# A change to a kernel

A Trainium2 kernel in raw Bass. Each change is traced through the code before it is run; then its result is given, and at the end why.

## The inputs

From the reference program:

~~~python
D_MODEL = 1024
BATCH = 1
SEQ = 256
DEPTH = 1
N_BRANCH = 4
BRANCH_W = D_MODEL // 2
DN_HEADS = 4
DN_DK = BRANCH_W // DN_HEADS
DN_DV = BRANCH_W // DN_HEADS
DN_CHUNK = 64
CONV_W = 4
GM_GROUPS = 4
GM_CH = BRANCH_W // GM_GROUPS
GM_CHUNK = 128
SW_HEADS = 8
SW_KV_HEADS = 2
SW_HD = BRANCH_W // SW_HEADS
SW_WINDOW = 128
SW_BLOCK = 128
MEM_LEN = 256
XM_HEADS = 4
XM_HD = BRANCH_W // XM_HEADS
EPS = 1e-6
NEG_INF = -1e30
IN_SPLITS = [
    3 * BRANCH_W,
    BRANCH_W,
    DN_HEADS,
    DN_HEADS,
    2 * BRANCH_W,
    BRANCH_W,
    SW_HEADS * SW_HD,
    SW_KV_HEADS * SW_HD,
    SW_KV_HEADS * SW_HD,
    BRANCH_W,
    XM_HEADS * XM_HD,
    BRANCH_W,
    N_BRANCH * D_MODEL,
]
D_IN = sum(IN_SPLITS)
DEPTH_2 = 2
N_MIXERS = 2
RMS_EPS = 1e-6
FFN_HIDDEN = 2816
Q_BLOCK = 128
NEG = -1e30
MLA_HEADS = 16
MLA_Q_LORA = 384
MLA_KV_LORA = 256
MLA_NOPE = 64
MLA_ROPE = 32
MLA_V = 64
ROPE_THETA = 10000.0
NSA_HEADS = 16
NSA_GROUPS = 4
NSA_QK = 64
NSA_V = 64
def setup_inputs(seed=0):
    out = dict(first_inputs(seed))
    for name, value in second_inputs(seed + 1).items():
        if name != "x":
            out[name + "_2"] = value
    return out
def setup_inputs(seed=0):
    import zlib
    import numpy as np
    out = dict(_drawn_inputs(seed))
    spreads = {}
    factors = {'norm_mem': 5.956,
     'sinks': 6.086,
     'ffn_norm_a_2': 8.0,
     'mix_norm_2': 8.0,
     'ffn_norm_b_2': 8.0,
     'final_norm_2': 32.648,
     'mla_q_norm_2': 8.0,
     'mla_kv_norm_2': 8.0,
     'nsa_cmp_pos_k_2': 22.44,
     'nsa_cmp_pos_v_2': 30.912,
     'rel_bias_2': 4.884}
    for name, (base, spread) in spreads.items():
        noise = np.random.default_rng([zlib.crc32(name.encode()), seed]).standard_normal(out[name].shape)
        drawn = base * np.exp(spread * noise) if base else spread * noise
        out[name] = __import__('jax').numpy.asarray(drawn.astype(out[name].dtype))
    for name, factor in factors.items():
        out[name] = (out[name] * factor).astype(out[name].dtype)
    return out
~~~

## The kernel

This version passes the check below. Parts that the changes do not touch are left out, as marked.

~~~python
import numpy as np
from contextlib import ExitStack
import concourse.bass as bass
from concourse import mybir
F32 = mybir.dt.float32
F32R = mybir.dt.float32r
ALU = mybir.AluOpType
ACT = mybir.ActivationFunctionType
AX = mybir.AxisListType
P = 128
S = 256
TT = S // P
D = 1024
KC = D // P
TW = 2048
CW = TW // KC
SLOTS = 3
EPS = 1e-6
# ... lines 19 to 21 left out
BW = 512
NBR = 4
DN_H = 4
# ... lines 25 to 27 left out
NSA_H, NSA_G, NSA_D = 16, 4, 64
NSA_R = NSA_H // NSA_G
CMP_L, CMP_ST = 32, 16
NCMP = (S - CMP_L) // CMP_ST + 1
BUCKETS = 32
PAIRS = TT * DN_H
# ... lines 34 to 40 left out
        for half in range(2):
# ... lines 42 to 56 left out
PLAN = plan()
USED = {"ba": KC * P, "ng": KC * P, "uq0": 1536, "uq1": 1536, "uq2": 1536, "uq3": 1536}
TILE = {n: i for i, n in enumerate(PLAN)}
NT = len(PLAN)
# ... lines 61 to 75 left out
LEVELS = 7
# ... lines 77 to 97 left out
    half = MLA_R // 2
# ... lines 99 to 104 left out
    level = np.zeros((P, LEVELS, P), np.float32)
# ... lines 106 to 137 left out
    stream = np.zeros((NT, P, TW), np.float32)
# ... lines 139 to 170 left out
    last = np.concatenate([win_m[:, 512:640], np.zeros((D, 64), np.float32), rope, rope[:, 16:],
                           rope[:, :16]], axis=1)
# ... lines 173 to 196 left out
    con, level, hot = constants()
    tok = lambda v: v[0].reshape(TT, P, D).transpose(1, 0, 2)
    blk = lambda w: w[0].reshape(CMP_L // 2, P, P).transpose(1, 0, 2).reshape(P, TW)
    pos = lambda p: p[0].reshape(CMP_L // 2, P).T
# ... lines 201 to 213 left out
def build(nc, A, out):
    ctx = ExitStack()
    with ctx:
# ... lines 217 to 220 left out
        raw = [sb(f"raw{i}", [P, TW]) for i in range(SLOTS)]
        high = [sb(f"high{i}", [P, TW], F32R) for i in range(SLOTS)]
        low = [sb(f"low{i}", [P, TW], F32R) for i in range(SLOTS)]
        x = sb("x", [P, TT, D])
        xs = sb("xs", [P, TT, D])
        nt = sb("nt", [P, 2, KC, S], F32R)
        nth, ntl = nt[:, 0], nt[:, 1]
# ... lines 228 to 231 left out
        SCR = 14336
# ... lines 233 to 235 left out
        scr = sb("scr", [P, SCR])
# ... lines 237 to 242 left out
        ps = [ctx.enter_context(nc.psum_tensor(f"ps{i}", [P, 512], F32)) for i in range(4)]
# ... lines 244 to 256 left out
        ident, upto, before, ones = (c_(n, P) for n in ("ident", "upto", "before", "ones"))
        causal, window = c_("causal", 256), c_("window", 256)
        used_small = [0]
        def tiny(w):
            used_small[0] += w
            assert used_small[0] <= 1000
            return small[:, used_small[0] - w:used_small[0]]
# ... lines 264 to 274 left out
        gm = carve(scr, [("u", 1024), ("z", 1024), ("v", 1024), ("w", 512), ("wt", 512), ("sq", 1024)], 2048)
# ... lines 276 to 289 left out
        nl = carve(late, [("w1", 4096), ("y", 2048), ("vc", 1024)])
        nt_ = carve(late, [("hot", 512), ("tbl", 16), ("line", 512)], 4096)
        sems = {}
        def s_(name):
            if name not in sems:
                sems[name] = ctx.enter_context(nc.semaphore(name))
            return sems[name]
        raw_here = [s_(f"raw_here{i}") for i in range(SLOTS)]
        w_high, w_low, w_used = s_("w_high"), s_("w_low"), s_("w_used")
# ... lines 299 to 303 left out
        def split_high(act, t, i=None):
            act.wait_ge(raw_here[t % SLOTS], val(16 * (t // SLOTS + 1), by(i, 16)))
            if t >= SLOTS:
                act.wait_ge(w_used, val(t - SLOTS + 1, by(i, SLOTS)))
            n = TW if i is not None else USED.get(PLAN[t], TW)
            nc.scalar.activation(high[t % SLOTS][:, 0:n], raw[t % SLOTS][:, 0:n], ACT.Copy).then_inc(w_high, 1)
        def split_low(dve, t, i=None):
            dve.wait_ge(w_high, val(t + 1, by(i, SLOTS)))
            n = TW if i is not None else USED.get(PLAN[t], TW)
            nc.vector.tensor_tensor(low[t % SLOTS][:, 0:n], raw[t % SLOTS][:, 0:n],
                                    high[t % SLOTS][:, 0:n].bitcast(F32), ALU.subtract).then_inc(w_low, 1)
        def plain_free(name):
            return UNIT[name] // 2
        def bank_of(name):
            return 4 + UNIT[name] % 2
        class Chain:
# ... lines 320 to 324 left out
            def link(self, ins):
                self.mark(ins)
                self.eng.wait_ge(self.sem, self.n)
            def join(self):
                self.eng.wait_ge(self.sem, self.n)
# ... lines 330 to 336 stand in the diff
            "mly": (as3(ml["y"], TT), 8, None) + NTY,
            "nsy": (as3(nl["y"], TT), 8, None) + NTY,
        }
        turn_at, n_ = {}, 0
# ... lines 341 to 343 left out
        turned, turn_high, turn_low = s_("turned"), s_("turn_high"), s_("turn_low")
        def turn_banks(name):
            n = TURNS[name][1]
            return [(b, turn_at[name] + b + 1, range(2 * b, min(2 * b + 2, n))) for b in range((n + 1) // 2)]
        def pe_turn(pe, name, waits={}):
            src = TURNS[name][0]
            for b, count, chunks in turn_banks(name):
                if b in waits:
                    pe.wait_ge(*waits[b])
                for c in chunks:
                    for t in range(TT):
# ... lines 355 to 363 stand in the diff
                    last = nc.scalar.activation(high_[:, 2 * b:2 * b + n, :], r3(ps[b][:, 0:256 * n], n), ACT.Copy)
                else:
                    for c in chunks:
                        at = 256 * (c - 2 * b)
# ... lines 368 to 376 stand in the diff
                    last = nc.vector.tensor_tensor(low_[:, 2 * b:2 * b + n, :], r3(ps[b][:, 0:256 * n], n),
                                                   high_[:, 2 * b:2 * b + n, :].bitcast(F32), ALU.subtract)
                else:
                    for c in chunks:
                        at = 256 * (c - 2 * b)
                        last = nc.vector.scalar_tensor_tensor(
                            out=low_[:, c, :], in0=ps[b][:, at:at + 256], scalar=vcol(gain, c),
                            in1=high_[:, c, :].bitcast(F32), op0=ALU.mult, op1=ALU.subtract)
                last.then_inc(turn_low, 1)
        def turn_done(name):
            return turn_at[name] + len(turn_banks(name))
        x_ready = s_("x_ready")
# ... lines 389 to 391 left out
        PARTS = 4
        def updated(name, part=PARTS - 1):
            return PARTS * UPDATES.index(name) + part + 1
# ... lines 395 to 401 stand in the diff
        norm_ss = {n: tiny(TT) for n in NORMS}
        norm_ms = {n: tiny(TT) for n in NORMS}
        norm_rs = {n: tiny(TT) for n in NORMS}
        half_rs = {n: tiny(TT) for n in LATE}
# ... lines 406 to 412 stand in the diff
            src = norm_src.get(name, x)
            for t in tiles:
                if name == "mem":
                    act.wait_ge(mem_here[t], 16)
                if name == "pre":
                    act.wait_ge(x_here, 16)
                if name in NORM_OF:
# ... lines 420 to 428 stand in the diff
                pool.wait_ge(norm_mean, TT * n + t + 1)
                nc.gpsimd.tensor_tensor(norm_rs[name][:, t:t + 1], norm_ms[name][:, t:t + 1], power[:, 0:1],
# ... lines 431 to 447 stand in the diff
                pe.wait_ge(norm_scaled, TT * n + t + 1)
# ... lines 449 to 454 left out
        LATE_GAIN = {"f0": "fa0", "mx0": "mx0", "f1": "fb0", "f2": "fa1", "mx1": "mx1", "f3": "fb1"}
        late_turned, late_high, late_low, late_diag, late_spread, late_root = (
# ... lines 457 to 466 left out
        def pe_late_turn(pe, name, t, chunks, part):
            pe.wait_ge(x_ready, updated(NORM_OF[name], part))
            for c in chunks:
                ins = nc.tensor.transpose(late_bank(name, c)[:, P * t:P * t + P], x[:, t, P * c:P * c + P], ident)
                if t == TT - 1 and c % 2:
                    ins.then_inc(late_turned, 1)
# ... lines 473 to 482 left out
        def dve_late_turn(dve, name, chunks):
            for c in chunks:
                dve.wait_ge(late_high, pair_at(name, c))
                nc.vector.scalar_tensor_tensor(out=ntl[:, c, :], in0=late_bank(name, c), scalar=vcol(LATE_GAIN[name], c),
                                               in1=nth[:, c, :].bitcast(F32), op0=ALU.mult,
                                               op1=ALU.subtract).then_inc(late_low, 1)
# ... lines 489 to 512 left out
        def split_product(out_, stat, mov, first, last):
            nc.tensor.matmul(out_, stat[0], mov[0], start=first, stop=False, skip_group_check=True)
            nc.tensor.matmul(out_, stat[0], mov[1], start=False, stop=False, skip_group_check=True)
            return nc.tensor.matmul(out_, stat[1], mov[0], start=False, stop=last, skip_group_check=True)
        def slot(t, k, w):
            return [h[t % SLOTS][:, 0:k * w].rearrange("p (k w) -> p k w", k=k) for h in (high, low)]
# ... lines 519 to 526 left out
        def by_feature(out_, wt, col, act_, ks, k0=0, pe=None, after=None):
# ... lines 528 to 540 left out
        def by_token(out_, wt, col, n, act_, ks, t, k0=0, pe=None, after=None):
# ... lines 542 to 546 left out
        NT_ = (nth, ntl)
        def pe_plain(pe, name, kind, after=None, acts=NT_):
            t, out_ = TILE[name], ps[bank_of(name)]
            weights_here(pe, t)
            if UNIT[name] >= 2:
                pe.wait_ge(bank_done[UNIT[name] % 2], plain_free(name))
            if kind == "F":
                for j in range(2):
                    last = by_feature(out_[:, S * j:S * j + S], slot(t, KC, CW), P * j, acts, KC, 0, pe,
                                      None if j else after)
            elif kind == "T":
                for j in range(TT):
                    last = by_token(out_[:, CW * j:CW * j + CW], slot(t, KC, CW), 0, CW, acts, KC, j, 0, pe,
                                    None if j else after)
            elif kind == "FT":
                by_feature(out_[:, 0:S], slot(t, KC, CW), 0, NT_, KC)
                for j in range(TT):
                    last = by_token(out_[:, S + P * j:S + P * j + P], slot(t, KC, CW), P, P, NT_, KC, j)
            elif kind == "TF":
                for j in range(TT):
                    by_token(out_[:, P * j:P * j + P], slot(t, KC, CW), 0, P, NT_, KC, j, 0, pe,
                             None if j else after)
                last = by_feature(out_[:, S:2 * S], slot(t, KC, CW), P, NT_, KC)
            else:
                last = by_feature(out_[:, 0:S], slot(t, KC, P), 0, NT_, KC)
            last.then_inc(w_used, 1)
        def pe_half(pe, name, kind, j):
            t, out_ = TILE[name], ps[bank_of(name)]
            if j == 0:
                weights_here(pe, t)
                pe.wait_ge(bank_done[UNIT[name] % 2], plain_free(name))
            if kind == "F":
                last = by_feature(out_[:, S * j:S * j + S], slot(t, KC, CW), P * j, NT_, KC)
            else:
                last = by_token(out_[:, CW * j:CW * j + CW], slot(t, KC, CW), 0, CW, NT_, KC, j)
            if j:
                last.then_inc(w_used, 1)
# ... lines 584 to 695 left out
        def pe_units(pe, first, n, lead, ready, fill=None, y=None):
# ... lines 697 to 784 left out
        def dve_units(dve, ch, first, n, evac, lead, sinks=False, y=None):
            for a in range(first, first + n + 4):
                if a == first + 2:
                    lead()
                if a < first + n:
# ... lines 790 to 809 left out
                    else:
                        ins = nc.vector.tensor_scalar(at_nm[r], at_mx[r], -u["scale"], None, ALU.mult)
# ... lines 812 to 825 left out
        def bc(ap, n):
# ... lines 827 to 834 stand in the diff
            if TILE[name] + 2 < NT:
                split_high(act, TILE[name] + 2)
# ... lines 837 to 844 stand in the diff
        d_beta, d_z, d_az, d_l, d_sp, d_ea, d_g, d_egc, d_dm, d_ekd = (tiny(PAIRS) for _ in range(10))
        d_gc = tiny(16)
        d_ss, d_ms, d_rs = tiny(16), tiny(16), tiny(16)
        d_os, d_om, d_or = tiny(PAIRS), tiny(PAIRS), tiny(PAIRS)
        d_bat = dn["kb"][0:2 * DN_H, 0:S]
        n_gt = scr[0:3 * NSA_H, 0:S]
        cin = dn["cin"].rearrange("p (c t) -> p c t", c=12)
        cact = dn["cact"].rearrange("p (c t) -> p c t", c=12)
        tok = dn["tok"].rearrange("p (t c d) -> p t c d", t=TT, c=12)
# ... lines 854 to 861 left out
        d_level = xs[:, 1, 0:LEVELS * P].rearrange("p (l i) -> p l i", l=LEVELS)
# ... lines 863 to 876 stand in the diff
# ... lines 877 to 900 left out
        def halves(banks):
            b = banks.rearrange("p (j half s) -> p j half s", j=2, half=2)
# ... lines 903 to 908 stand in the diff
            name = f"f{f}"
            def first_gate():
# ... lines 911 to 916 left out
                ready = 4 if by_rows(name) else 6
# ... lines 918 to 958 left out
            def down(t, c, i=None, first=False):
# ... lines 960 to 969 left out
                last.then_inc(w_used, 1)
            def last_down(t, c):
# ... lines 972 to 991 stand in the diff
# ... lines 992 to 1006 left out
        def act_ffn(act, f, follow=None):
# ... lines 1008 to 1069 left out
        def dve_ffn(dve, f, follow=None):
# ... lines 1071 to 1089 left out
            def rest(c, i=None):
                dve.wait_ge(ff_hhigh, val(c + 1, by(i, 1)))
# ... lines 1092 to 1098 stand in the diff
                    dve.wait_ge(w_used, tb + 3 * FT)
                xo = x[:, tt, 512 * half:512 * half + 512]
                nc.vector.scalar_tensor_tensor(out=xo, in0=ps[2 * tt + half][:, :],
                                               scalar=half_rs[f"f{f}"][:, tt:tt + 1], in1=xo, op0=ALU.mult,
                                               op1=ALU.add).then_inc(x_ready, 1)
# ... lines 1104 to 1136 left out
            nc.vector.tensor_tensor(htl_last, r3(ff["h"], 2), hth_last.bitcast(F32), ALU.subtract).then_inc(ff_hlow, 1)
# ... lines 1138 to 1151 stand in the diff
            s_("mg_" + n) for n in ("sig", "mul", "add", "high", "low", "post"))
        MB = TILE["gate000"]
        MERGED = [(0, 4, 1), (4, 6, 2), (6, 8, 3)]
        def pe_merge_gates(pe, n, half, i=None):
# ... lines 1156 to 1164 left out
        def pe_merge_up(pe, n, half, i=None):
# ... lines 1166 to 1230 left out
        mq, mk_ = r3(ml["q"], MLA_H), r3(ml["k"], MLA_H)
# ... lines 1232 to 1241 stand in the diff
        n_mx, n_sum, n_inv, n_cg = (tiny(TT * NSA_H) for _ in range(4))
# ... lines 1243 to 1249 left out
        xx5 = [r3(ns["xk"], NSA_G + 1), r3(ns["xv"], NSA_G + 1)]
        w1s = nl["w1"].rearrange("p (m j f) -> p m j f", m=2, j=CMP_L // 2)
        vcd = r3(nl["vc"], NSA_G)
# ... lines 1253 to 1255 left out
        def doubled(dst, bank, c_dst):
            src = r3(bank, 2)
# ... lines 1258 to 1264 left out
        def _(sp):
            for t in range(TT):
# ... lines 1267 to 1273 stand in the diff
            for t in range(1, SLOTS):
                sp.dma_start(raw[t][:], A["stream"][t]).then_inc(raw_here[t], 16)
            with sp.Fori(1, (NT - 1) // SLOTS) as i:
                for c in range(SLOTS):
                    tile = sp.snap(i * SLOTS + c)
                    sp.wait_ge(w_low, i * SLOTS + (c - SLOTS + 1))
                    sp.dma_start(raw[c][:], A["stream"][bass.ds(tile, 1)].rearrange("o p w -> (o p) w"))\
                        .then_inc(raw_here[c], 16)
# ... lines 1282 to 1291 stand in the diff
            nc.gpsimd.memset(one_col, 1.0).then_inc(setup_done, 1)
            pool.wait_ge(setup_done, 2)
            nc.gpsimd.memset(sw["k"], 0.0).then_inc(zeroed, 1)
            pool_norm(pool, "mem")
            pool_norm(pool, "pre")
            pool.wait_ge(turn_low, turn_done("ym"))
# ... lines 1298 to 1316 stand in the diff
            nc.gpsimd.tensor_scalar(norm_ms["post"], norm_ss["post"], 1.0 / D, EPS, ALU.mult, ALU.add)\
# ... lines 1318 to 1335 left out
            pool.dma_start(nt_["hot"][0:BIAS_ROWS, :], A["hot"]).then_inc(ns_tbl, 16)
            pool.dma_start(nt_["tbl"][0:BIAS_ROWS, :], A["bucket_bias"]).then_inc(ns_tbl, 16)
# ... lines 1338 to 1349 stand in the diff
            pool.wait_ge(ns_lined, 16)
# ... lines 1351 to 1362 stand in the diff
                for j, name in enumerate(names):
# ... lines 1364 to 1366 left out
# ... lines 1367 to 1384 stand in the diff
                act_step(act, name)
# ... lines 1386 to 1419 left out
            act.wait_ge(gm_y, 1)
# ... lines 1421 to 1427 stand in the diff
                act_step(act, name)
# ... lines 1429 to 1482 left out
            for j in range(4):
                name = f"out{j}"
                act_step(act, name)
                o = r3(read_bank(act, name), TT)
# ... lines 1487 to 1493 stand in the diff
            for j in range(3):
# ... lines 1495 to 1497 left out
                for c in (2 * j, 2 * j + 1):
                    src = bank[:, S * (c % 2):S * (c % 2) + S]
# ... lines 1500 to 1565 left out
            act_units(act, NSA0, 2 * NSA_H, act_vw, y="nsy")
# ... lines 1567 to 1592 stand in the diff
                dve_step(dve, names[1])
# ... lines 1594 to 1597 left out
            dve_step(dve, "swq0")
# ... lines 1599 to 1605 stand in the diff
                                          b[64 * kv:64 * kv + 64, 0:S])
# ... lines 1607 to 1612 left out
            dve_step(dve, "gmv0")
# ... lines 1614 to 1620 stand in the diff
                                               in1=rowof("gmn", 512), op0=ALU.mult, op1=ALU.mult)\
                    .then_inc(gm_vn, 1)
# ... lines 1623 to 1685 left out
            nc.vector.tensor_tensor(d_dm, d_gc[:, 8:16], d_gc[:, 0:8], ALU.subtract).then_inc(dn_gcd, 1)
            for n in range(PAIRS):
# ... lines 1688 to 1694 stand in the diff
                ch.mark(nc.vector.tensor_tensor(tok[:, t, 0:8, :], tok[:, t, 0:8, :], bc(d_rs[:, 8 * t:8 * t + 8], P),
# ... lines 1696 to 1768 left out
# ... lines 1769 to 1775 stand in the diff
            wait_bank(dve, "dnz1")
            nc.vector.tensor_tensor(o, o, d_sz, ALU.mult).then_inc(dn_out, 1)
# ... lines 1778 to 1781 left out
            for n, (a, b, _) in enumerate(MERGED):
                dve.wait_ge(mg_high, n + 1)
                nc.vector.tensor_tensor(NTM[1][:, a:b, :], r3(mg["m"][:, S * a:S * b], b - a),
                                        NTM[0][:, a:b, :].bitcast(F32), ALU.subtract).then_inc(mg_low, 1)
            dve.wait_ge(mg_post, 16)
# ... lines 1787 to 1793 stand in the diff
# ... lines 1794 to 1868 left out
            def add_to_x(norm, names):
                for j, name in enumerate(names):
# ... lines 1871 to 1876 left out
                    nc.vector.tensor_copy(mark_col, one_col).then_inc(x_ready, 1)
                dve_late_turn(dve, norm, range(4, KC))
# ... lines 1879 to 1884 stand in the diff
                root_row_here(dve, "mx1")
                dst = xx5[m][:, 0:NSA_G, :].rearrange("p (c two) s -> p two c s", two=2)
                for g in range(2):
                    c = slice(64 * g, 64 * g + 64)
                    nc.vector.tensor_tensor(dst[0:64, g], src[c], root_two[c], ALU.mult)
                    ins = nc.vector.tensor_tensor(dst[64:128, g, :, 0:S - 1], src[c, :, 1:S], root_two[c, :, 1:S],
# ... lines 1891 to 1899 left out
                    bank_read("ng", nc.vector.tensor_tensor(n_gt, read_bank(dve, "ng")[0:48, 0:S],
                                                            root_row[0:48, :], ALU.mult))
            def double_keys(name, dst):
                for o_, i_, c in doubled(dst, read_bank(dve, name), NSA_G):
                    ins = nc.vector.tensor_tensor(o_, i_, root_two[c], ALU.mult)
                bank_read(name, ins)
# ... lines 1906 to 1928 stand in the diff
# ... lines 1929 to 1947 left out
# ... lines 1948 to 1954 stand in the diff
                    n = 2 * t + half
                    dve.wait_ge(ns_co, n + 1)
# ... lines 1957 to 1976 left out
# ... lines 1977 to 1992 stand in the diff
# ... lines 1993 to 2201 left out
                pe_late_turn_both(pe, "f1", j - 1)
# ... lines 2203 to 2210 stand in the diff
                last = nc.tensor.transpose(ps[6][:, 48 * t:48 * t + 48], n_gt[:, P * t:P * t + P],
# ... lines 2212 to 2278 left out
    A = {k: nc.dram_tensor(f"in_{k}", v.shape, F32, kind="ExternalInput").ap() for k, v in arrays.items()}
# ... lines 2280 to 2284 left out
~~~

## The check

Each version is built for the chip and then run in the instruction-level simulator with its race detector on. The run must end, and the outputs must be finite and agree with the reference within bounds. A version can fail by a data race, a semaphore race, a deadlock, NaN or inf, wrong values, a read of memory that it has not written, or a refusal by the build. The simulator fills memory that was never written with NaN and refuses most reads of bytes that still belong to an earlier tile. The race detector takes semaphore waits and drains, with what follows from them, as order. Queue order serves between TensorE's matmuls and transposes, except in the row-tile case below; on another engine it does not order a compute instruction's write after an earlier compute instruction's read, whatever the distance. It also counts as data races, when nothing orders them, two engines on one PSUM bank and 32-partition quadrant, reads included; two matmuls from different row tiles of one tiling mode into one bank and quadrant; and two Pool instructions in which different Q7 cores both read or both write the same 16 partitions, the cores being counted from each operand's start partition. A wait on an engine's compute instruction covers its earlier compute instructions. Most reads of SBUF or PSUM bytes last written under another tensor's name are refused, padding included.

## Change 1, to the kernel above

~~~diff
--- before.py
+++ after.py
@@ -330,7 +330,7 @@
         as3 = lambda ap, n: ap.rearrange("p (t c) -> p t c", t=n)
         NTM, NTY = (nt_m[:, 0], nt_m[:, 1]), (nt_y[:, 0], nt_y[:, 1])
         TURNS = {
-            "mem": (xs, 8, "mem", nth, ntl), "pre": (xs, 8, "pre", nth, ntl),
+            "mem": (xs, 8, "mem") + NTM, "pre": (xs, 8, "pre", nth, ntl),
             "ym": (as3(xm["y"], TT), 4, None, yth[:, 3], ytl[:, 3]),
             "yc": (as3(sw["y"], TT), 4, None, yth[:, 2], ytl[:, 2]),
             "ya": (as3(dn["kt"], TT), 4, None, yth[:, 0], ytl[:, 0]),
@@ -355,9 +355,9 @@
                         at = 256 * (c - 2 * b) + P * t
                         last = nc.tensor.transpose(ps[b][:, at:at + P], src[:, t, P * c:P * c + P], ident)
                 last.then_inc(turned, 1)
-        def act_turn(act, name):
+        def act_turn(act, name, banks=slice(None)):
             _, _, gain, high_, _ = TURNS[name]
-            for b, count, chunks in turn_banks(name):
+            for b, count, chunks in turn_banks(name)[banks]:
                 act.wait_ge(turned, count)
                 if gain is None:
                     n = len(chunks)
@@ -368,9 +368,9 @@
                         last = nc.scalar.activation(high_[:, c, :], ps[b][:, at:at + 256], ACT.Copy,
                                                     scale=vcol(gain, c))
                 last.then_inc(turn_high, 1)
-        def dve_turn(dve, name):
+        def dve_turn(dve, name, banks=slice(None)):
             _, _, gain, high_, low_ = TURNS[name]
-            for b, count, chunks in turn_banks(name):
+            for b, count, chunks in turn_banks(name)[banks]:
                 dve.wait_ge(turn_high, count)
                 if gain is None:
                     n = len(chunks)
@@ -395,7 +395,7 @@
         def by_rows(name):
             return NORM_OF[name].startswith("ffn")
         NORMS = ["mem", "pre", "post", "f0", "mx0", "f1", "f2", "mx1", "f3", "final"]
-        SCALED = ["mem", "pre", "final"]
+        SCALED = ["mem", "pre"]
         LATE = ["f0", "mx0", "f1", "f2", "mx1", "f3"]
         SPREAD = ["f0", "f1", "f2", "mx1", "f3"]
         norm_src = {"mem": scr[:, 0:TT * D].rearrange("p (t c) -> p t c", t=TT)}
@@ -406,7 +406,8 @@
         power = tiny(16)
         one_col = tiny(1)
         mark_col = tiny(1)
-        post_ss, post_squared = tiny(TT * 4), s_("post_squared")
+        final_ss, final_squared = tiny(PARTS), TT * 4
+        post_ss, squared = tiny(TT * 4), s_("squared")
         norm_sum, norm_mean, norm_root, norm_scaled = (s_(n) for n in ("norm_sum", "norm_mean", "norm_root",
                                                                       "norm_scaled"))
         def act_norm(act, name, tiles=range(TT)):
@@ -420,9 +421,9 @@
                     act.wait_ge(x_ready, updated(NORM_OF[name], 2 + t if by_rows(name) else PARTS - 1))
                 nc.scalar.activation(xs[:, t, :], src[:, t, :], ACT.Square,
                                      accum_out=norm_ss[name][:, t:t + 1]).then_inc(norm_sum, 1)
-        def pool_norm(pool, name):
+        def pool_norm(pool, name, tiles=range(TT)):
             n = NORMS.index(name)
-            for t in range(TT):
+            for t in tiles:
                 pool.wait_ge(norm_sum, TT * n + t + 1)
                 nc.gpsimd.tensor_scalar(norm_ms[name][:, t:t + 1], norm_ss[name][:, t:t + 1], 1.0 / D, EPS, ALU.mult,
                                         ALU.add).then_inc(norm_mean, 1)
@@ -431,17 +432,12 @@
                                         ALU.pow).then_inc(norm_root, 1)
         def root_here(eng, name, t=TT - 1):
             eng.wait_ge(norm_root, TT * NORMS.index(name) + t + 1)
-        def dve_norm(dve, name, gain=None):
+        def dve_norm(dve, name):
             src = norm_src.get(name, x)
             for t in range(TT):
                 root_here(dve, name, t)
-                root = norm_rs[name][:, t:t + 1]
-                if gain is None:
-                    ins = nc.vector.tensor_scalar(xs[:, t, :], src[:, t, :], root, None, ALU.mult)
-                else:
-                    ins = nc.vector.scalar_tensor_tensor(out=xs[:, t, :], in0=src[:, t, :], scalar=root, in1=gain,
-                                                         op0=ALU.mult, op1=ALU.mult)
-                ins.then_inc(norm_scaled, 1)
+                nc.vector.tensor_scalar(xs[:, t, :], src[:, t, :], norm_rs[name][:, t:t + 1], None, ALU.mult)\
+                    .then_inc(norm_scaled, 1)
         def pe_norm(pe, name):
             n = SCALED.index(name)
             for t in range(TT):
@@ -827,8 +823,16 @@
             return ap.unsqueeze(2).broadcast_to([ap.shape[0], ap.shape[1], n])
         def rep(ap, n):
             return ap.unsqueeze(1).broadcast_to([ap.shape[0], n, ap.shape[1]])
-        zeroed = s_("zeroed")
+        zeroed, mixer_mean, mixer_root = s_("zeroed"), s_("mixer_mean"), s_("mixer_root")
+        ZEROED = ["sw_k", "conv", "ks", "xk", "xv", "vc", "cmp", "kw"]
+        MIXERS = ["gm", "dn_in", "dn_out"]
+        def zeroed_here(eng, name):
+            eng.wait_ge(zeroed, ZEROED.index(name) + 1)
+        def mixer_root_here(eng, name):
+            eng.wait_ge(mixer_root, MIXERS.index(name) + 1)
         setup_done, out_written = s_("setup_done"), s_("out_written")
+        first_here = [s_(f"first_here{b}") for b in range(3)]
+        first_high, first_low = s_("first_high"), s_("first_low")
         mem_here, ident_here, x_here, row_here = [s_("mem_here0"), s_("mem_here1")], s_("ident_here"), s_("x_here"), \
             s_("row_here")
         def act_step(act, name):
@@ -837,8 +841,8 @@
         def dve_step(dve, name):
             if TILE[name] + 2 < NT:
                 split_low(dve, TILE[name] + 2)
-        gm_loaded, gm_sum, gm_mean, gm_root, gm_vn, gm_wturned, gm_wmask, gm_mixed, gm_y, gm_high, gm_low = (
-            s_("gm_" + n) for n in ("loaded", "sum", "mean", "root", "vn", "wturned", "wmask", "mixed", "y",
+        gm_loaded, gm_sum, gm_vn, gm_wturned, gm_wmask, gm_mixed, gm_y, gm_high, gm_low = (
+            s_("gm_" + n) for n in ("loaded", "sum", "vn", "wturned", "wmask", "mixed", "y",
                                     "high", "low"))
         gm_ss, gm_ms, gm_rs = tiny(TT), tiny(TT), tiny(TT)
         d_ba = tiny(16)
@@ -863,14 +867,14 @@
         d_sz = late[:, 3072:4096]
         heads = lambda ap: ap.rearrange("p (t h d) -> p t h d", t=TT, h=DN_H)
         pair = lambda ap, n: ap[:, P * n:P * n + P]
-        (dn_conv, dn_act, dn_turn, dn_tok, dn_sum, dn_mean, dn_root, dn_ready, dn_fm, dn_fa, dn_fd, dn_absz,
+        (dn_conv, dn_act, dn_turn, dn_tok, dn_sum, dn_ready, dn_fm, dn_fa, dn_fd, dn_absz,
          dn_exps, dn_g, dn_gcs, dn_gcd, dn_egs, dn_diff, dn_ed, dn_kk, dn_la, dn_lm, dn_p, dn_pc, dn_y,
-         dn_t, dn_u, dn_uc, dn_wc, dn_o0, dn_sc, dn_ws, dn_vnd, dn_o1, dn_osum, dn_omean, dn_oroot, dn_out,
-         dn_level, dn_zeroed, dn_setup, dn_tap0, dn_bas) = (
-            s_("dn_" + n) for n in ("conv", "act", "turn", "tok", "sum", "mean", "root", "ready", "fm", "fa", "fd",
+         dn_t, dn_u, dn_uc, dn_wc, dn_o0, dn_sc, dn_ws, dn_vnd, dn_o1, dn_osum, dn_out,
+         dn_level, dn_setup, dn_tap0, dn_bas) = (
+            s_("dn_" + n) for n in ("conv", "act", "turn", "tok", "sum", "ready", "fm", "fa", "fd",
                                     "absz", "exps", "g", "gcs", "gcd", "egs", "diff", "ed", "kk", "la",
                                     "lm", "p", "pc", "y", "t", "u", "uc", "wc", "o0", "sc", "ws", "vnd", "o1",
-                                    "osum", "omean", "oroot", "out", "level", "zeroed", "setup",
+                                    "osum", "out", "level", "setup",
                                     "tap0", "bas"))
         kn_ = lambda t: [tok[:, t, 4 + h, :] for h in range(DN_H)]
         qn_ = lambda t: [tok[:, t, h, :] for h in range(DN_H)]
@@ -903,6 +907,8 @@
             return b[:, :, 0, :], b[:, :, 1, :]
         hth_last, htl_last = nth[:, KC - 2:KC, :], ntl[:, KC - 2:KC, :]
         QUARTERS = [(tt, half) for half in range(2) for tt in range(TT)]
+        def quarters(follow):
+            return QUARTERS if follow else [(tt, half) for tt in range(TT) for half in range(2)]
         def pe_ffn(pe, f, follow=None):
             tb = TILE[f"f{f}g0"]
             n0 = FT * f
@@ -972,20 +978,20 @@
                 weights_here(pe, t)
                 pe.wait_ge(ff_hlow, c + 1)
                 w = slot(t, 2, D)
-                for q, (tt, half) in enumerate(QUARTERS):
+                for q, (tt, half) in enumerate(quarters(follow)):
                     for j in range(2):
                         if follow and q == 2 and j == 1:
                             pe_late_turn(pe, follow, 0, range(4), 0)
                         if follow and q == 3 and j == 0:
                             pe_late_turn(pe, follow, 1, range(4), 1)
-                        if follow and q == 3 and j == 1:
-                            pe_late_turn(pe, follow, 0, range(4, KC), 2)
                         last = split_product(ps[2 * tt + half][:, :],
                                              [h[:, j, P * tt:P * tt + P] for h in (hth_last, htl_last)],
                                              [a[:, j, 512 * half:512 * half + 512] for a in w], False, j == 1)
                     if q < 3:
                         last.then_inc(ff_quarter, 1)
                 last.then_inc(w_used, 1)
+                if follow:
+                    pe_late_turn(pe, follow, 0, range(4, KC), 2)
             first_gate()
             up(tb + 1, n0)
             pe_late_root(pe, name)
@@ -1092,7 +1098,7 @@
                 nc.vector.tensor_tensor(htl[:, :, :], r3(ff["h"], 2), hth[:, :, :].bitcast(F32), ALU.subtract)\
                     .then_inc(ff_hlow, 1)
             def update(q):
-                tt, half = QUARTERS[q]
+                tt, half = quarters(follow)[q]
                 if q < 3:
                     dve.wait_ge(ff_quarter, 3 * f + q + 1)
                 else:
@@ -1138,14 +1144,12 @@
             split_low(dve, te + 4)
             update(0)
             update(1)
+            update(2)
             if follow:
                 dve_late_turn(dve, follow, range(0, 2))
-            update(2)
-            if follow:
-                dve_late_turn(dve, follow, range(2, 4))
             update(3)
             if follow:
-                dve_late_turn(dve, follow, range(4, KC))
+                dve_late_turn(dve, follow, range(2, KC))
             if tb + 3 * FT + 1 < NT:
                 split_low(dve, tb + 3 * FT + 1)
         mg_sig, mg_mul, mg_add, mg_high, mg_low, mg_post = (
@@ -1232,10 +1236,10 @@
         mrot = mlc["rot"]
         rope_ = c_("rope", S)
         (ns_w1, ns_tbl, ns_line, ns_linec, ns_lined, ns_bias, ns_hid, ns_hc, ns_kc, ns_kcd, ns_vc,
-         ns_vcd, ns_cs, ns_cm, ns_ce, ns_posed, ns_ct, ns_ctc, ns_co, ns_cy, ns_zero, ns_pos, ns_pos0, ns_gt, ns_gate) = (
+         ns_vcd, ns_cs, ns_cm, ns_ce, ns_posed, ns_ct, ns_ctc, ns_co, ns_cy, ns_pos, ns_gt, ns_gate) = (
             s_("ns_" + n) for n in ("w1", "tbl", "line", "linec", "lined", "bias", "hid", "hc", "kc",
-                                    "kcd", "vc", "vcd", "cs", "cm", "ce", "posed", "ct", "ctc", "co", "cy", "zero",
-                                    "pos", "pos0", "gt", "gate"))
+                                    "kcd", "vc", "vcd", "cs", "cm", "ce", "posed", "ct", "ctc", "co", "cy",
+                                    "pos", "gt", "gate"))
         n_gate = tiny(TT * 48)
         n_hid = [tiny(64), tiny(64)]
         n_pos, n_kc = tiny(2), tiny(NSA_G * 2 * NCMP)
@@ -1267,7 +1271,9 @@
                 sp.dma_start(norm_src["mem"][:, t, :], A["mem"][:, t, :]).then_inc(mem_here[t], 16)
             sp.dma_start(ident, A["con"][:, 0:P]).then_inc(ident_here, 16)
             sp.dma_start(vec[:], A["vec"]).then_inc(ident_here, 16)
-            sp.dma_start(raw[0][:], A["stream"][0]).then_inc(raw_here[0], 16)
+            for b in range(4):
+                c = slice(512 * b, 512 * b + 512)
+                sp.dma_start(raw[0][:, c], A["stream"][0, :, c]).then_inc(raw_here[0] if b == 3 else first_here[b], 16)
             sp.dma_start(x[:, :, :], A["x"]).then_inc(x_here, 16)
             sp.dma_start(con[:, P:NCON], A["con"][:, P:NCON]).then_inc(row_here, 16)
             sp.dma_start(row[:], A["row"]).then_inc(row_here, 16)
@@ -1282,10 +1288,11 @@
             t = NT - 1
             sp.wait_ge(w_low, t - SLOTS + 1)
             sp.dma_start(raw[t % SLOTS][:], A["stream"][t]).then_inc(raw_here[t % SLOTS], 16)
-            for t in range(TT):
-                sp.wait_ge(norm_scaled, TT * SCALED.index("final") + t + 1)
-                sp.dma_start(out[:, t, :], xs[:, t, :]).then_inc(out_written, 16)
-            sp.wait_ge(out_written, 16 * TT)
+            for q in range(PARTS):
+                c = slice(512 * (q % 2), 512 * (q % 2) + 512)
+                sp.wait_ge(norm_scaled, TT * len(SCALED) + q + 1)
+                sp.dma_start(out[:, q // 2, c], xs[:, q // 2, c]).then_inc(out_written, 16)
+            sp.wait_ge(out_written, 16 * PARTS)
         @block.gpsimd
         def _(pool):
             nc.gpsimd.memset(power, -0.5).then_inc(setup_done, 1)
@@ -1298,19 +1305,19 @@
             pool.dma_start(gm["w"], A["spatial"].rearrange("p g q -> p (g q)")).then_inc(gm_loaded, 16)
             pool.dma_start(xs[:, 1, 0:LEVELS * P], A["level"]).then_inc(dn_level, 16)
             pool.wait_ge(gm_sum, TT)
-            nc.gpsimd.tensor_scalar(gm_ms, gm_ss, 1.0 / BW, EPS, ALU.mult, ALU.add).then_inc(gm_mean, 1)
-            pool.wait_ge(gm_mean, 1)
-            nc.gpsimd.tensor_tensor(gm_rs, gm_ms, power[:, 0:TT], ALU.pow).then_inc(gm_root, 1)
+            nc.gpsimd.tensor_scalar(gm_ms, gm_ss, 1.0 / BW, EPS, ALU.mult, ALU.add).then_inc(mixer_mean, 1)
+            pool.wait_ge(mixer_mean, 1)
+            nc.gpsimd.tensor_tensor(gm_rs, gm_ms, power[:, 0:TT], ALU.pow).then_inc(mixer_root, 1)
             pool.wait_ge(gm_low, 1)
-            nc.gpsimd.memset(cin[:, :, 0:3], 0.0).then_inc(dn_zeroed, 1)
+            nc.gpsimd.memset(cin[:, :, 0:3], 0.0).then_inc(zeroed, 1)
             pool.wait_ge(dn_sum, 2)
-            nc.gpsimd.tensor_scalar(d_ms, d_ss, 1.0, EPS, ALU.mult, ALU.add).then_inc(dn_mean, 1)
-            pool.wait_ge(dn_mean, 1)
-            nc.gpsimd.tensor_tensor(d_rs, d_ms, power, ALU.pow).then_inc(dn_root, 1)
+            nc.gpsimd.tensor_scalar(d_ms, d_ss, 1.0, EPS, ALU.mult, ALU.add).then_inc(mixer_mean, 1)
+            pool.wait_ge(mixer_mean, 2)
+            nc.gpsimd.tensor_tensor(d_rs, d_ms, power, ALU.pow).then_inc(mixer_root, 1)
             pool.wait_ge(dn_osum, 1)
-            nc.gpsimd.tensor_scalar(d_om, d_os, 1.0 / P, EPS, ALU.mult, ALU.add).then_inc(dn_omean, 1)
-            pool.wait_ge(dn_omean, 1)
-            nc.gpsimd.tensor_tensor(d_or, d_om, power[:, 0:PAIRS], ALU.pow).then_inc(dn_oroot, 1)
+            nc.gpsimd.tensor_scalar(d_om, d_os, 1.0 / P, EPS, ALU.mult, ALU.add).then_inc(mixer_mean, 1)
+            pool.wait_ge(mixer_mean, 3)
+            nc.gpsimd.tensor_tensor(d_or, d_om, power[:, 0:PAIRS], ALU.pow).then_inc(mixer_root, 1)
             pool.wait_ge(turn_low, turn_done("ya"))
             pool.dma_start(mg["post"], A["post"]).then_inc(mg_post, 16)
             pool.wait_ge(norm_sum, TT * (NORMS.index("post") + 1))
@@ -1338,12 +1345,12 @@
             nc.gpsimd.memset(ns["ks"], 0.0).then_inc(zeroed, 1)
             nc.gpsimd.memset(n_kc, 0.0)
             for m in range(2):
-                nc.gpsimd.memset(xx5[m][:, NSA_G, :], 0.0).then_inc(ns_pos0, 1)
-            pool.wait_ge(ns_pos0, 2)
+                nc.gpsimd.memset(xx5[m][:, NSA_G, :], 0.0).then_inc(zeroed, 1)
+            zeroed_here(pool, "xv")
             pool.wait_ge(ns_w1, 48)
             for m in range(2):
                 nc.gpsimd.tensor_copy(xx5[m][:, NSA_G, 0:CMP_L:2], poss[:, m, :]).then_inc(ns_posed, 1)
-            nc.gpsimd.memset(nl["vc"], 0.0).then_inc(ns_zero, 1)
+            nc.gpsimd.memset(nl["vc"], 0.0).then_inc(zeroed, 1)
             pool_late_root(pool, "f2")
             pool.wait_ge(ns_linec, 1)
             pool.dma_start(line, nt_["line"][0:NSA_H, :]).then_inc(ns_lined, 16)
@@ -1351,12 +1358,16 @@
             pool.dma_start(nbias, bass.AP(line.tensor, S - P + 1, [[1, P], [2 * S, NSA_H], [1, S]]))\
                 .then_inc(ns_bias, 16)
             pool_late_root(pool, "mx1")
-            nc.gpsimd.memset(xs[:, 0, :], 0.0).then_inc(ns_zero, 1)
+            nc.gpsimd.memset(xs[:, 0, :], 0.0).then_inc(zeroed, 1)
             pool.wait_ge(ns_hid, 1)
             nc.gpsimd.memset(ns["kw"], 0.0).then_inc(zeroed, 1)
             pool_late_root(pool, "f3")
             pool.dma_start(scr[:, 4096:4096 + D], A["final"]).then_inc(mg_post, 16)
-            pool_norm(pool, "final")
+            for t in range(TT):
+                pool.wait_ge(squared, final_squared + 2 * t + 2)
+                nc.gpsimd.tensor_tensor(norm_ss["final"][:, t:t + 1], final_ss[:, 2 * t:2 * t + 1],
+                                        final_ss[:, 2 * t + 1:2 * t + 2], ALU.add).then_inc(norm_sum, 1)
+                pool_norm(pool, "final", (t,))
         @block.scalar
         def _(act):
             def act_added(act, norm, names):
@@ -1367,18 +1378,20 @@
                 act_late_turn(act, norm, range(4, KC))
                 act_norm(act, norm)
             act_norm(act, "mem")
-            split_high(act, 0)
             act.wait_ge(ident_here, 32)
-            act_turn(act, "mem")
+            for b in range(4):
+                c = slice(512 * b, 512 * b + 512)
+                act.wait_ge(raw_here[0] if b == 3 else first_here[b], 16)
+                nc.scalar.activation(high[0][:, c], raw[0][:, c], ACT.Copy).then_inc(w_high if b == 3 else first_high, 1)
+                act_turn(act, "mem", slice(b, b + 1))
             split_high(act, 1)
             for name, dst in (("mk0", xm["k"][:, 0:512]), ("mk1", xm["k"][:, 512:1024])):
                 act_step(act, name)
                 bank_read(name, nc.scalar.activation(dst, read_bank(act, name)[:, :], ACT.Copy))
             act_step(act, "mv0")
-            act_step(act, "mv1")
             act.wait_ge(turn_low, turn_done("mem"))
             act_norm(act, "pre")
-            act.wait_ge(w_used, TILE["mv1"] + 1)
+            act_step(act, "mv1")
             act_turn(act, "pre")
             for j in range(2):
                 name = f"xmq{j}"
@@ -1421,7 +1434,7 @@
             nc.scalar.activation(yth[:, 1], r3(gm["sq"], 4), ACT.Copy).then_inc(gm_high, 1)
             ch = Chain(act, "act_chain")
             act_step(act, "ba")
-            act.wait_ge(dn_zeroed, 1)
+            zeroed_here(act, "conv")
             act.wait_ge(gm_low, 1)
             for j in range(6):
                 name = f"dn{j}"
@@ -1487,7 +1500,7 @@
                 for t in range(TT):
                     last = nc.scalar.activation(xs[:, t, CW * j:CW * j + CW], o[:, t, :], ACT.Square,
                                                 accum_out=post_ss[:, 4 * t + j:4 * t + j + 1])
-                last.then_inc(post_squared, 1)
+                last.then_inc(squared, 1)
             act_late_turn(act, "f0", range(KC))
             act_norm(act, "f0")
             act_ffn(act, 0, "mx0")
@@ -1567,26 +1580,38 @@
             act_step(act, "nvw")
             act_added(act, "f3", [f"nsao{j}" for j in range(4)])
             act_ffn(act, 3)
-            act_norm(act, "final")
+            for q in range(PARTS):
+                act.wait_ge(x_ready, updated("ffn3", q))
+                nc.scalar.activation(xs[:, q // 2, 512 * (q % 2):512 * (q % 2) + 512],
+                                     x[:, q // 2, 512 * (q % 2):512 * (q % 2) + 512], ACT.Square,
+                                     accum_out=final_ss[:, q:q + 1]).then_inc(squared, 1)
         @block.vector
         def _(dve):
             ch = Chain(dve, "dve_chain")
             dve_norm(dve, "mem")
-            split_low(dve, 0)
-            dve_turn(dve, "mem")
+            for b in range(4):
+                c = slice(512 * b, 512 * b + 512)
+                if b == 3:
+                    dve.wait_ge(w_high, 1)
+                else:
+                    dve.wait_ge(first_high, b + 1)
+                nc.vector.tensor_tensor(low[0][:, c], raw[0][:, c], high[0][:, c].bitcast(F32), ALU.subtract)\
+                    .then_inc(w_low if b == 3 else first_low, 1)
+                dve_turn(dve, "mem", slice(b, b + 1))
             split_low(dve, 1)
             dve.wait_ge(row_here, 32)
             nc.vector.tensor_scalar(neg_sink, rowof("sink", SW_H), -1.0, None, ALU.mult).then_inc(dn_setup, 1)
             dve_step(dve, "mk0")
             dve_step(dve, "mk1")
+            dve_step(dve, "mv0")
+            dve_norm(dve, "pre")
+            dve_step(dve, "mv1")
             for j in range(2):
                 name = f"mv{j}"
-                dve_step(dve, name)
-                if j == 1:
-                    dve_norm(dve, "pre")
                 bank_read(name, nc.vector.tensor_copy(as3(xm["v"], TT)[:, :, CW * j:CW * j + CW],
                                                       r3(read_bank(dve, name), TT)))
-            dve_turn(dve, "pre")
+                if j == 0:
+                    dve_turn(dve, "pre")
             for name in ("xmq0", "xmq1", "xmz0"):
                 dve_step(dve, name)
             def dve_z(names):
@@ -1599,7 +1624,7 @@
             dve_step(dve, "swq1")
             dve_step(dve, "swkv")
             b = read_bank(dve, "swkv")
-            dve.wait_ge(zeroed, 1)
+            zeroed_here(dve, "sw_k")
             for kv in range(SW_KV):
                 for half in range(2):
                     nc.vector.tensor_copy(padded(sw["k"], kv, half)[64 * half:64 * half + 64],
@@ -1614,7 +1639,7 @@
             dve_step(dve, "gmv1")
             dve_turn(dve, "yc")
             dve_step(dve, "gmu0")
-            dve.wait_ge(gm_root, 1)
+            mixer_root_here(dve, "gm")
             for t in range(TT):
                 c = slice(512 * t, 512 * t + 512)
                 nc.vector.scalar_tensor_tensor(out=gm["v"][:, c], in0=gm["v"][:, c], scalar=gm_rs[:, t:t + 1],
@@ -1688,7 +1713,7 @@
                 nc.vector.scalar_tensor_tensor(out=pair(d_E, n), in0=pair(ps[1 + n // 4], n % 4),
                                                scalar=d_gc[:, n:n + 1], in1=upto, op0=ALU.subtract, op1=ALU.mult)\
                     .then_inc(dn_diff, 1)
-            dve.wait_ge(dn_root, 1)
+            mixer_root_here(dve, "dn_in")
             rs = r3(d_rs, TT)
             ch.link(nc.vector.tensor_scalar(rs[:, :, 0:DN_H], rs[:, :, 0:DN_H], float(P) ** -0.5, None, ALU.mult))
             for t in range(TT):
@@ -1769,7 +1794,7 @@
             ch.link(nc.vector.tensor_tensor(d_P, o, o, ALU.mult))
             nc.vector.tensor_reduce(d_os, r3(d_P, PAIRS), AX.X, ALU.add).then_inc(dn_osum, 1)
             merge_split_low(dve, MB + 2, None)
-            dve.wait_ge(dn_oroot, 1)
+            mixer_root_here(dve, "dn_out")
             ch.link(nc.vector.tensor_tensor(r3(o, PAIRS), r3(o, PAIRS), bc(d_or, P), ALU.mult))
             ch.link(nc.vector.tensor_tensor(r3(o, PAIRS), r3(o, PAIRS), rep(rowof("onorm", P), PAIRS), ALU.mult))
             wait_bank(dve, "dnz0")
@@ -1787,7 +1812,7 @@
             for j in range(4):
                 name = f"out{j}"
                 dve_step(dve, name)
-                dve.wait_ge(post_squared, j + 1)
+                dve.wait_ge(squared, j + 1)
                 if j == 3:
                     nc.vector.tensor_reduce(norm_ss["post"], r3(post_ss, TT), AX.X, ALU.add).then_inc(norm_sum, TT)
                 c = slice(CW * j, CW * j + CW)
@@ -1879,6 +1904,7 @@
             add_to_x("f1", [f"mlao{j}" for j in range(4)])
             dve_ffn(dve, 1, "f2")
             dve_ffn(dve, 2, "mx1")
+            dve.wait_ge(late_diag, TT * (SPREAD.index("mx1") + 1))
             for m, name in enumerate(("nkc", "nvc")):
                 dve_step(dve, name)
                 src = r3(read_bank(dve, name), 2)
@@ -1906,23 +1932,23 @@
             dve_step(dve, "nks")
             dve.wait_ge(ns_hid, 1)
             nc.vector.tensor_copy(n_pos, ps[1][:, NSA_G * NCMP:NSA_G * NCMP + P + 1:P]).then_inc(ns_pos, 1)
-            dve.wait_ge(zeroed, 2)
+            zeroed_here(dve, "ks")
             double_keys("nks", ns["ks"])
             dve_step(dve, "nvs")
             dve.wait_ge(ns_kc, 1)
-            dve.wait_ge(ns_zero, 1)
+            zeroed_here(dve, "vc")
             kc_ = r3(ps[2][0:64, 0:NSA_G * NCMP], NSA_G)
             nc.vector.tensor_copy(kc2[0:64, :, 0, :], kc_)
             nc.vector.tensor_copy(kc2[64:128, :, 1, :], kc_).then_inc(ns_kcd, 1)
             dve.wait_ge(ns_vc, 1)
-            dve.wait_ge(ns_zero, 1)
+            zeroed_here(dve, "vc")
             for r in range(NSA_R):
                 ins = nc.vector.tensor_copy(vcd[32 * r:32 * r + NCMP, :, 64 * r:64 * r + 64],
                                             r3(ps[3][32 * r:32 * r + NCMP, 0:NSA_G * 64], NSA_G))
             ins.then_inc(ns_vcd, 1)
             dve.wait_ge(ns_cs, 1)
             dve.wait_ge(ns_bias, 16)
-            dve.wait_ge(ns_zero, 2)
+            zeroed_here(dve, "cmp")
             got = ps[7].rearrange("p (t h n) -> p t h n", t=TT, h=NSA_H)
             for t in range(TT):
                 c = slice(NSA_H * t, NSA_H * t + NSA_H)
@@ -1948,7 +1974,7 @@
             for b in range(2):
                 dve.wait_ge(ns_ct, b + 1)
                 nc.vector.tensor_copy(sct[:, 512 * b:512 * b + 512], ps[b][:, :]).then_inc(ns_ctc, 1)
-            dve.wait_ge(zeroed, 3)
+            zeroed_here(dve, "kw")
             double_keys("nkw", ns["kw"])
             for t in range(TT):
                 for half in range(2):
@@ -1977,16 +2003,32 @@
             add_to_x("f3", [f"nsao{j}" for j in range(4)])
             dve_ffn(dve, 3)
             dve.wait_ge(mg_post, 32)
-            dve_norm(dve, "final", scr[:, 4096:4096 + D])
+            for q in range(PARTS):
+                t, c = q // 2, slice(512 * (q % 2), 512 * (q % 2) + 512)
+                root_here(dve, "final", t)
+                nc.vector.scalar_tensor_tensor(out=xs[:, t, c], in0=x[:, t, c], scalar=norm_rs["final"][:, t:t + 1],
+                                               in1=scr[:, 4096 + 512 * (q % 2):4608 + 512 * (q % 2)], op0=ALU.mult,
+                                               op1=ALU.mult).then_inc(norm_scaled, 1)
         @block.tensor
         def _(pe):
             pe.wait_ge(ident_here, 32)
             pe_norm(pe, "mem")
-            pe_plain(pe, "mk0", "F", "mem")
-            pe_plain(pe, "mk1", "F")
-            pe_plain(pe, "mv0", "T")
-            pe_plain(pe, "mv1", "T")
+            w, out_ = slot(0, KC, CW), ps[bank_of("mk0")]
+            for k in range(KC):
+                if k % 2 == 0:
+                    pe.wait_ge(turn_low, turn_at["mem"] + k // 2 + 1)
+                    if k == 6:
+                        pe.wait_ge(w_low, 1)
+                    else:
+                        pe.wait_ge(first_low, k // 2 + 1)
+                for j in range(2):
+                    last = split_product(out_[:, S * j:S * j + S], [v[:, k, P * j:P * j + P] for v in w],
+                                         [a[:, k, :] for a in NTM], k + j == 0, k == KC - 1)
+            last.then_inc(w_used, 1)
+            pe_plain(pe, "mk1", "F", None, NTM)
+            pe_plain(pe, "mv0", "T", None, NTM)
             pe_norm(pe, "pre")
+            pe_plain(pe, "mv1", "T", None, NTM)
             pe_plain(pe, "xmq0", "F", "pre")
             pe_plain(pe, "xmq1", "F")
             pe_plain(pe, "xmz0", "T")
@@ -2203,8 +2245,10 @@
             pe_ffn(pe, 1, "f2")
             pe_ffn(pe, 2, "mx1")
             pe_first_feature(pe, "nkc", "mx1")
+            pe_half(pe, "nvc", "F", 0)
             pe_late_root(pe, "mx1")
-            for name in ("nvc", "nq0", "ng", "nq1", "nq2", "nq3"):
+            pe_half(pe, "nvc", "F", 1)
+            for name in ("nq0", "ng", "nq1", "nq2", "nq3"):
                 pe_plain(pe, name, "N" if name == "ng" else "F")
             pe.wait_ge(ns_gate, 1)
             for t in range(TT):
~~~

### Trace

1. Hunks in order.
   - `TURNS["mem"]` now targets `NTM`, not `nth, ntl`.
   - `act_turn`/`dve_turn` gain a `banks` slice.
   - `SCALED` loses "final".
   - `final_ss` (4 columns) and `final_squared = TT * 4` are new; `post_squared` becomes `squared`.
   - `pool_norm` takes tiles; `dve_norm` loses gain.
   - `zeroed` with list `ZEROED` replaces several semaphores; `mixer_mean`/`mixer_root` replace three pairs; `first_here`, `first_high` and `first_low` are new.
   - `quarters(follow)` reorders the last FFN; the late turn of chunks 4..7, t=0 moves behind the last quarter; the DVE late turns regroup.
   - SP loads stream tile 0 in four pieces and writes the output in four.
   - Pool, ACT and DVE get the quartered final norm.
   - ACT and DVE split tile 0 in four; the start order of mv0/mv1/pre changes.
   - DVE waits on `late_diag` before nkc; PE unrolls mk0 over k and splits nvc in two halves around `pe_late_root`.

2. Mem turn. `(xs, 8, "mem") + NTM` has five fields, and both turn functions unpack five. `turn_banks` returns a list of four, so `slice(b, b + 1)` yields bank b. Where `nt_m` lies is in left-out lines. mk0, mk1, mv0 and mv1 all receive `NTM`, so every printed reader follows the move.

3. Tile 0 in four pieces. Are the counts right? The DMAs for b=0..2 bring `first_here[b]` to 16 and b=3 brings `raw_here[0]` to 16. ACT raises `first_high` to 1, 2, 3, then `w_high` to 1. DVE waits the same values and raises `first_low` to 1, 2, 3, then `w_low` to 1. PE at k=0, 2, 4 waits `first_low` 1, 2, 3, and at k=6 waits `w_low` 1. Each k spans CW=256 columns, so block b covers k=2b and 2b+1. SP refills `raw[0]` at `w_low` 1, which follows all four reads. Closed by `pe.wait_ge(w_low, 1)`.

4. Does mk0's single start damage its second half? Only k=0, j=0 has start true, and it clears the bits of the whole 2 KiB bank. At k=0, j=1 the first product lands on clear bits in columns 256..511 and overwrites. Later products add. The Trainium skill's PSUM page names this idiom for groups in disjoint columns, so the sums stand.

5. Startup order.
   - ACT: after mk1 and split_high(4), `act_norm(act, "pre")` writes `xs` behind `turn_low` of mem, so the mem transposes have finished reading. Then comes split_high(5), which waits `w_used` 3 (mv0).
   - PE: mk0, mk1 and mv0 need no pre result. `pe_norm` pre waits on DVE's scaling, which needs only ACT's squares and Pool. mv1 follows.
   - DVE: split_low(5), then the mv0 read, then the pre turn.
   - xmq0 needs `bank_done[0]` at 2, which the mv0 read gives.
   
   The removed `act.wait_ge(w_used, TILE["mv1"] + 1)` protected `nth` from mem readers, and those now read `NTM`. No cycle appears.

6. `zeroed` order in Pool code: sw k 1, cin 2, ks 3, xk 4, xv 5, vc 6, `xs` 7, kw 8. `ZEROED` lists the same order, and each wait uses index + 1. The mixer counts run gm 1, dn_in 2, dn_out 3, with Pool waiting `mixer_mean` 1, 2, 3. These agree.

7. FFN tails. With follow, update(2) waits `ff_quarter` 3f+3, which PE raises before its late turn, and update(3) waits on `w_used`, raised before `pe_late_turn(pe, follow, 0, range(4, KC), 2)`. PE then waits for part 2 from update(2). No cycle is printed. Without follow, PE and DVE both use (0,0), (0,1), (1,0), (1,1), and update q still writes the half it reads.

8. nvc half 0 takes the same `bank_done` wait before its first product, and half 1 raises `w_used`. The DVE wait on `late_diag` asks for TT*(3+1)=8. Its incrementing lines are left out, so nothing is concluded there.

9. Output. `norm_scaled` stands at 4 after mem and pre. SP waits 5, 6, 7, 8, and DVE adds four, once per quarter. The slice `4096 + 512*(q%2)` to `4608 + 512*(q%2)` is 512 wide. These counts fit.

10. Final squares: does `squared` reach Pool's thresholds? Pool waits `final_squared + 2 * t + 2` with `final_squared` = TT*4 = 8, that is 10 for t=0 and 12 for t=1. The increments before the final are in the out loop on ACT:
    - `for j in range(4)` runs an inner `for t in range(TT)` that only sets `last = nc.scalar.activation(...)`.
    - `last.then_inc(squared, 1)` stands at the inner loop's own indentation, outside it, so it fires once per j.
    - The total is 4, not 8. DVE agrees: it waits `squared` at `j + 1`, at most 4, and then reduces `post_ss` for both tiles.

11. The final loop on ACT runs q=0..3, one increment each, with `accum_out=final_ss[:, q:q + 1]`. Its x_ready waits are satisfiable, so `squared` goes 5, 6, 7, 8 and stops. Could a left-out line raise it? The name replaces `post_squared` in this diff, and every line using the new name is therefore a changed, printed line. The maximum is 8.

12. Consequence. Pool stops at `pool.wait_ge(squared, 10)`. `norm_sum` for "final" is never raised, so `norm_root` for final is not either. DVE stops at `root_here(dve, "final", 0)`, `norm_scaled` stays at 4, and SP waits for 5 for ever. ACT and PE have nothing left that could release Pool. The wait comes after all other work, so no schedule avoids it.

13. Weighing. The startup, the zero counts, the mixer counts and the FFN reordering close on their printed lines. The aliasing of `nt_m` and the source of `late_diag` cannot be seen. The threshold 8 against a real count of 4 is certain on every schedule. The forecast is that the run works through to the final norm and then hangs, with Pool waiting for 10 on a semaphore that ends at 8.

Verdict before the run: it deadlocks (chance of passing: 3 in 100).

### Result

The version deadlocked.

~~~text
DeadlockException: Deadlock detected!
simulate(): machine quiescent with 15 timeline(s) still parked — deadlock:
  The program has branches, so an instruction said to be still to come may never run.
  Core 0: PL is stuck at I-261 (TensorTensor, kernel.py:1368): squared (Sem112) is 8 and must be >= 10. Everything found on this core that adds to it has run
~~~

## Trying a fix

Steps 10 to 12 found this fault. The message's `squared` (Sem112) at 8 is four increments from the `out` loop plus four from the final loop, and the 10 is `final_squared + 2 * t + 2` at t=0 with `final_squared = TT * 4`. The base has to be the four earlier increments.

~~~diff
--- before.py
+++ after.py
@@ -407,5 +407,5 @@
         one_col = tiny(1)
         mark_col = tiny(1)
-        final_ss, final_squared = tiny(PARTS), TT * 4
+        final_ss, final_squared = tiny(PARTS), 4
         post_ss, squared = tiny(TT * 4), s_("squared")
         norm_sum, norm_mean, norm_root, norm_scaled = (s_(n) for n in ("norm_sum", "norm_mean", "norm_root",
~~~

With the base at 4, Pool waits for 6 and 8, which are the counts after the two quarters of each tile, so each sum follows both of its squares. The DVE waits at 1 to 4 stay as they are. The remaining risk is a race or wrong value in the final norm or output that the hang hid, such as the quartered writes of `xs` against the squares; those follow `norm_root`, which follows them. Chance of passing: 85 in 100.

The patched version passed the check.

The run confirms that a base of 4 frees the final norm and that nothing hidden behind the hang fails the check; the patched version was not run on a chip. The patch cures the fault, with Pool's sums still waiting for both squares of their tile, and gives up nothing of the change. A semaphore of its own for the final squares, counted from 0, would also serve.

## Why change 1 failed

The rule is that a wait for at least a count passes only if the increments that run can reach that count; it comes from the code and the message. Before the change `post_squared` served the out loop alone, and the squares of the final norm raised `norm_sum` directly in `act_norm`, so no base had to be added to the counts of `post_squared`. A chip would hang as well (not run): the Trainium skill's page on debugging hangs lists unsatisfiable semaphore waits among the causes.

The trace in hindsight. Steps 10 and 11 decided it, and they hold.

Step 12 has one false phrase, "The wait comes after all other work": DVE's four scalings of the final norm and SP's four stores come after it and depend on it. The conclusion stands without it. Step 13's "threshold 8" names the base; the thresholds are 10 and 12, as step 10 has them. Step 7's phrase "before its late turn" does not hold for the turn on part 0: that turn, at `q == 2` and `j == 1`, stands before that increment of `ff_quarter`. It waits only for update(0), so the finding of no cycle stands.

Step 2 left the place of `nt_m` open and step 8 the increments of `late_diag`; both rest on left-out lines. The bank count in step 5 also uses `UNIT`, which is not printed. The patched version keeps these lines and passed, so the simulator accepts them.

To carry over. When a change lets a second stage share a semaphore, count the earlier increments at the indentation of their `then_inc`, not from the size of the array they fill, and compare the final total with each new wait.
